# A change to a kernel

A Trainium2 kernel in raw Bass for eight cores. Each change is traced through the code before it is run; then its result is given, and at the end why.

## The inputs

From the reference program:

~~~python
D_MODEL = 1024
BATCH = 16
SEQ = 256
DEPTH = 2
DEC_BATCH = 4
DEC_SEQ = 2048
PAST_LEN = 512
GRID_W = 64
N_HEADS = 8
N_KV_HEADS = 2
HEAD_DIM = 64
GQA_GROUP = N_HEADS // N_KV_HEADS
ATTN_WIDTH = N_HEADS * HEAD_DIM
KV_WIDTH = N_KV_HEADS * HEAD_DIM
WINDOW = 128
BLOCK = 128
ROPE_BASE = 10000.0
CONV_WIDTH = 512
CHUNK = 128
GMLP_WIDTH = 1024
GMLP_GROUPS = 8
GMLP_GROUP_DIM = GMLP_WIDTH // GMLP_GROUPS
D_FF = 2816
EPS = 1e-6
NEG_INF = -1e30
N_EVEN = (DEPTH + 1) // 2
N_ODD = DEPTH // 2
N_ATTN_LAYERS = N_EVEN
EVEN_IN_WIDTH = ATTN_WIDTH + 2 * KV_WIDTH + 3 * CONV_WIDTH
kernel_name = 'hybrid_prefix_diffusion_step'
def setup_inputs(seed: int = 0) -> dict:
    key = jax.random.key(seed)
    ks = jax.random.split(key, 24)
    def nrm(k, shape, scale):
        return jax.random.normal(k, shape, jnp.float32) * scale
    D = D_MODEL
    return {
        'x_prompt': nrm(ks[0], (BATCH, SEQ, D), 1.0),
        'x_sample': nrm(ks[1], (DEC_BATCH, DEC_SEQ, D), 1.0),
        'cache_k': nrm(ks[2], (DEC_BATCH, N_ATTN_LAYERS, PAST_LEN, N_KV_HEADS, HEAD_DIM), 1.0),
        'cache_v': nrm(ks[3], (DEC_BATCH, N_ATTN_LAYERS, PAST_LEN, N_KV_HEADS, HEAD_DIM), 1.0),
        'c': nrm(ks[4], (DEC_BATCH, D), 1.0),
        'c_ctx': nrm(ks[5], (D,), 1.0),
        'ada_w': nrm(ks[6], (DEPTH, D, 6 * D), 0.5 * D ** -0.5),
        'ada_b': nrm(ks[7], (DEPTH, 6 * D), 0.02),
        'norm_mix_g': 1.0 + nrm(ks[8], (DEPTH, D), 0.05),
        'norm_ffn_g': 1.0 + nrm(ks[9], (DEPTH, D), 0.05),
        'w_in_even': nrm(ks[10], (N_EVEN, D, EVEN_IN_WIDTH), D ** -0.5),
        'q_norm_g': 1.0 + nrm(ks[11], (N_EVEN, HEAD_DIM), 0.05),
        'k_norm_g': 1.0 + nrm(ks[12], (N_EVEN, HEAD_DIM), 0.05),
        'sink_logit': nrm(ks[13], (N_EVEN, N_HEADS), 0.5),
        'short_conv_w': nrm(ks[14], (N_EVEN, 3, CONV_WIDTH), 3 ** -0.5),
        'w_out_even': nrm(ks[15], (N_EVEN, ATTN_WIDTH + CONV_WIDTH, D), (ATTN_WIDTH + CONV_WIDTH) ** -0.5),
        'w_in_odd': nrm(ks[16], (N_ODD, D, 2 * GMLP_WIDTH), D ** -0.5),
        'gmlp_norm_g': 1.0 + nrm(ks[17], (N_ODD, GMLP_WIDTH), 0.05),
        'w_spatial': nrm(ks[18], (N_ODD, GMLP_GROUPS, CHUNK, CHUNK), 0.5 * CHUNK ** -0.5),
        'b_spatial': 1.0 + nrm(ks[19], (N_ODD, GMLP_GROUPS, CHUNK), 0.1),
        'w_out_odd': nrm(ks[20], (N_ODD, GMLP_WIDTH, D), GMLP_WIDTH ** -0.5),
        'w_up': nrm(ks[21], (DEPTH, D, 2 * D_FF), D ** -0.5),
        'ffn_conv_w': nrm(ks[22], (DEPTH, 3, 2 * D_FF), 3 ** -0.5),
        'w_down': nrm(ks[23], (DEPTH, D_FF, D), D_FF ** -0.5),
    }
~~~

## The kernel

This version passes the check below. Parts that the changes do not touch are left out, as marked.

~~~python
import math
from collections import Counter, deque, namedtuple
from contextlib import ExitStack
import numpy as np
import concourse.bass as bass
import concourse.mybir as mybir
from concourse.bass_utils import run_bass_kernel_spmd
F32 = mybir.dt.float32
BF16 = mybir.dt.bfloat16
U8 = mybir.dt.uint8
AF = mybir.ActivationFunctionType
ALU = mybir.AluOpType
# ... lines 13 to 16 left out
NFC = 22
NS_IN = 1281
NPR = 256
XW = 1672
C_SA = 1
C_SB = 771
# ... lines 23 to 37 left out
SB = Tok("sb", C_SB, 385, 0)
# ... lines 39 to 60 left out
class Queue:
# ... lines 62 to 64 left out
    def wait_ge(self, sem, value):
        if value > self.seen.get(sem.name, 0):
            self.seen[sem.name] = value
            self.e.wait_ge(sem, value)
FIRST_PIECES = """
# ... lines 70 to 74 left out
    fa4 ma6 r fa3 ma5 ma7 c01 r q23 fa6 Sb q22 v20 r c21 fa7 mb2 mb0 w c21 mb3 fb0 mb4 fa5 vx1 fb2 qx4 mb1 r fb1
    c21 mb5 mb6 fb3 fb5 fb6 vx0 mb7 v21 fb7 fb4 c12 c12 vp0 c12 v22 c13 c13 qp0 w qp2 r qp3 *k c13 qp1 c02 qp4
# ... lines 77 to 89 stand in the diff
    f25 ma2 f26 g0 g1 sb0 u07 f27 g2 ma0 G0 fa0 Sb g3 u10 u11 G1 ma1 G2 fa2 fa1 ma3 g4 ma5 ma4 u12 fa3 fa4 fa5
    u13 ma6 mb2 u14 u15 ma7 u16 u17 fa7 o00 o01 fa6 o02 G3 mb0 fb0 o03 fb2 mb1 g5 G4 mb6 o04 mb5 o05 o06 o07 sA0
    u20 u21 fb6 fb5 fb1 mb4 sA1 mb3 fb4 u22 g6 u23 u24 G5 g7 u25 fb3 mb7 fb7 g8 SA u26 mA4 u27 mA0 fA4 mA5 G6
    fA0 mA1 o10 o11 g9 up0 mA3 fA5 mA2 fA1 fA2 fA3 o12 up1 G7 up2 up3 up4 G8 o13 o14 mA7 fA7 mA6 ga fA6 o15 gb
    up5 o16 up6 up7 G9 o17 o20 sB0 Ga o21 gc x U h5 Gb o22 o23 sB1 Gc o24 o25 SB mB0 o26 o27 mB2 op0 op1 op2 op3
    mB1 op4 fB1 fB0 op5 mB3 op6 fB3 op7 mB4 fB2 fB4 mB5 mB6 mB7 fB6 fB7 fB5
# ... lines 96 to 101 left out
Dup = namedtuple("Dup", "n what dst src cols at")
# ... lines 103 to 109 left out
Vu = namedtuple("Vu", "n sx c0 nt vb pblk bank h")
Cv = namedtuple("Cv", "n part j wi bank h")
# ... lines 112 to 118 stand in the diff
DnLd = namedtuple("DnLd", "l q slot load free")
Up = namedtuple("Up", "n l j jj slot load c0 nc off bg bv h prev free")
UpEnd = namedtuple("UpEnd", "prev free")
Dn = namedtuple("Dn", "n l o tok slot load lo st bank acts")
Ug = namedtuple("Ug", "n o tok bank load h")
Ga = namedtuple("Ga", "n c0 b0 b1 load h")
Gb = namedtuple("Gb", "n c0 m b0 b1 u")
Mark = namedtuple("Mark", "what")
Store = namedtuple("Store", "n o tok dx")
Warm = namedtuple("Warm", "n l bank load")
Unit = namedtuple("Unit", "i it q0 qn qw ki nk cached kc0 vb kn mk masked q qp")
# ... lines 130 to 133 left out
    def __init__(self, l, which, tok, xin, sq, rs, ring, sq_eng, pieces, mul, fin, dst="hT", dbase=None):
        self.l = l
        self.which = which
# ... lines 137 to 158 left out
def order():
    steps = []
    count = Counter()
    def add(kind, *fields):
        st = kind(*fields)
        steps.append(st)
        return st
# ... lines 166 to 168 left out
    free = deque(range(8))
    def bank():
        b = free.popleft()
        free.append(b)
        return b
# ... lines 174 to 220 left out
        st = add(Sq, num("sq_" + nm.sq_eng), nm, nm.sq_eng, piece * w, piece * w + w)
# ... lines 222 to 241 left out
        assert tm not in tm_open and nm.n is not None
# ... lines 243 to 256 left out
    def norm(nm, at=0, sq_step=1, sum_lag=2, mul_lag=2, step=1.0, fin_lag=1, name=None, after=None):
# ... lines 258 to 272 left out
        end = m + fin_lag
# ... lines 274 to 277 left out
        st = add(Dup, num("dup"), what, dst, src, n, at)
# ... lines 279 to 330 left out
    def v_unit(sx, c0, nt, vb, name, pblk=None):
# ... lines 332 to 339 left out
        assert not any(parts[o] for o in parts if o != (j, wi))
# ... lines 341 to 344 left out
        kind, a, b = word[0], word[1:2], word[2:3]
# ... lines 346 to 390 left out
    free = deque((6, 7))
# ... lines 392 to 397 left out
    units = []
    it_of = {}
    masked = 0
    for blk in (0, 1, "p00", "p01", "p10", "p11", 2, 3, 4, 5, 6, 7, 8, 9):
        it = it_of[blk] = len(it_of)
# ... lines 403 to 410 left out
        for kb, mk in ((blk - 1, 0), (blk, None), (blk + 1, 1)):
# ... lines 412 to 416 left out
        for ki, (cached, kc0, vb, kn, mk) in enumerate(kbs):
            masked += 2 * (mk is not None)
            units.append(Unit(len(units), it, kcol(blk) if blk < 9 else 1155, 32 if blk == 9 else 128, 1 if blk == 9 else 128,
                              ki, len(kbs), cached, kc0, vb, kn, mk, masked, q, 5 if blk == 9 else 0))
    NU = len(units)
# ... lines 422 to 428 left out
    def oproj(l, tok, o, load, att, dup_need=0):
        st = add(Op, num("op"), l, tok, o, bank(), load, att, dup_need)
        x_at[tok.name] = ("o_x", st.n + 1)
# ... lines 432 to 437 stand in the diff
            i = at["u"]
            if i < NU:
                add(AtS, units[i])
# ... lines 441 to 457 stand in the diff
            if a == "m":
                assert count["cv"] == 16 and not any(parts.values())
                dup("mix", 768, 770, 1, "mix768", (16, 0, 0))
            else:
                assert at["o1"] == KC
# ... lines 463 to 468 stand in the diff
            at["o" + a] += 1
        elif kind == "s":
            assert at["o0" if a == "A" else "o1"] == KC
# ... lines 472 to 483 left out
        else:
# ... lines 485 to 490 stand in the diff
    acts = {}
    dn_load = Counter()
    dn_used = Counter()
    def down(l, ps, o, tok, slot, load, lo, st_, wis):
        need = tuple(max(acts[l, ps, j, wi] for wi in wis) for j in range(NFC))
        st = add(Dn, num("dn"), l, o, tok, slot, load, lo, st_, bank(), need)
        x_at[tok.name] = ("d_x", st.n + 1)
# ... lines 498 to 536 left out
    def c_norm(l, which, tok, name, dbase=None):
        return Norm(l, which, tok, name, "sq1", "rs1", TM3, "act", 4, "p", "a", "hT", dbase)
    def ffn_norms(l, which, toks, at=0):
# ... lines 540 to 583 left out
        kind, a, b = word[0], word[1:2], word[2:3]
# ... lines 585 to 653 left out
def build():
    nc = bass.Bass("TRN2", target_bir_lowering=False)
    def din(name, shape):
        return nc.dram_tensor(name, list(shape), F32, kind="ExternalInput")
    def dout(name, shape):
        return nc.dram_tensor(name, list(shape), F32, kind="ExternalOutput")
# ... lines 660 to 665 left out
    d_cv = din("cv", [128, 4, 2, 64])
# ... lines 667 to 680 left out
    d_cst = din("consts", [128, 2, 128])
    d_msk = din("masks", [128, 2, 512])
# ... lines 683 to 688 left out
    def norm_of(l, which, tok):
        return next(nm for nm in norms if nm.l == l and nm.which == which and nm.tok is tok)
# ... lines 691 to 694 left out
    ops0 = max(st.n + 1 for st in steps if type(st) is Op and st.l == 0)
    j0_parts = max(3 * st.n + 3 for st in steps if type(st) is Cv and st.j == 0)
    j1_parts = max(3 * st.n + 3 for st in steps if type(st) is Cv and st.j == 1)
    es = ExitStack()
    with es:
        es.enter_context(nc.sbuf_tensor("arena", [128, USABLE], U8))
# ... lines 701 to 707 stand in the diff
        l_x = {f"x{i}": sem(f"l_x{i}") for i in range(5)}
        l_x0b = sem("l_x0b")
        l_ada = {n: sem(f"l_ada_{n}") for n in ("f0", "f1", "f2", "f3", "a", "b")}
        l_cj = [sem(f"l_cj{i}") for i in range(3)]
        l_kc, l_vc, l_msk, l_gvn, l_bsp, l_wst = (sem(f"l_{n}") for n in ("kc", "vc", "msk", "gvn", "bsp", "wst"))
        l_s = {f"S{i}": sem(f"l_slab{i}") for i in range(3)}
        l_up = [sem(f"l_up{i}") for i in range(4)]
        l_dn = [sem(f"l_down{i}") for i in range(2)]
# ... lines 716 to 731 stand in the diff
        tiles = {}
        def place(name, shape, off, dt=BF16):
# ... lines 734 to 736 left out
            assert off % 32 == 0 and off + size <= USABLE, (name, off, size)
            tiles[name] = nc.alloc_sbuf_tensor_at(name, list(shape), dt, offset=BASE + off)
            return tiles[name]
        at = [0]
        def al(name, shape, dt=F32):
            size = 4 if dt is F32 else 2
            for n in shape[1:]:
                size *= n
            t = place(name, shape, at[0], dt)
            at[0] += -(-size // 32) * 32
            return t
        xT = al("xT", [128, KC, XW])
        hT = al("hT", [128, KC, XW], BF16)
        small = al("small", [128, 448])
# ... lines 751 to 763 stand in the diff
        part = {}
        o_ = 0
        for nm, shp in (("cond", (KC, 2)), ("adab", (2, 48)), ("gmix", (2, KC)), ("gffn", (2, KC)), ("qkg", (4,)),
                        ("scw", (4, 3)), ("fcw", (2, 2 * NFC, 3)), ("sink", (2, 4))):
            n = math.prod(shp)
            v = small[:, o_:o_ + n]
# ... lines 770 to 775 left out
        cond, adab, qkg, scw, fcw, sink = (part[n] for n in ("cond", "adab", "qkg", "scw", "fcw", "sink"))
# ... lines 777 to 779 left out
        def pb(name, shape, off, dt=F32):
            return place(name, shape, PB + off, dt)
# ... lines 782 to 789 left out
        w_up = [sl(f"w_up{i}", [128, KC, 512], 8192 * i) for i in range(4)]
        for i in range(4):
# ... lines 792 to 802 stand in the diff
        knf = pb("knf", [128, 512], 47840)
        pb("tm3", [128, 385], 47840)
        vst = pb("vst", [128, 4, 128], 49888)
        qk_sq = [pb(f"qk_sq{i}", [128, 512], 51936 + 7008 * i, BF16) for i in range(2)]
        qk_rs = [pb(f"qk_rs{i}", [128, 512], 52960 + 7008 * i) for i in range(2)]
        qk_t2 = [pb(f"qk_t2{i}", [128, 386], 55008 + 7008 * i) for i in range(2)] + [sl("qk_t22", [128, 386], 37984, F32)]
# ... lines 809 to 815 stand in the diff
            pb(f"tmx{i}", [128, 385], 65952 + 1568 * i)
        for i in range(3):
# ... lines 818 to 850 left out
        def tensor_program(e):
            pe = Queue(e)
            drained = [()] * 8
            def open_bank(b):
                for s, v in drained[b]:
                    pe.wait_ge(s, v)
            def mm8(out, lhs, rhs):
                for k in range(KC):
                    ins = e.matmul(out, lhs(k), rhs(k), start=(k == 0), stop=(k == KC - 1))
# ... lines 860 to 864 left out
            def norm_sum(st):
# ... lines 866 to 868 left out
                if nm.paired:
                    pe.wait_ge(n_acc, nm.adds)
                    for k in range(2):
                        ins = e.matmul(ps[:, st.bank, 0:n], ones_bf[:, :], tiles[nm.sq][:, k, 0:n], start=(k == 0), stop=(k == 1))
                for sq in (() if nm.paired else nm.parts):
                    pe.wait_ge(n_sqa if sq.eng == "act" else n_sqp, sq.n + 1)
                    for k in range(sq.k0, sq.k1):
                        ins = e.matmul(ps[:, st.bank, 0:n], ones_bf[:, :], tiles[nm.sq][:, k, 0:n],
# ... lines 877 to 879 left out
            def modulation(st):
# ... lines 881 to 884 left out
                for fc in range(4):
                    ins = mm8(ps[:, st.bank, 2 * fc:2 * fc + 2], lambda k: w[:, k, fc * 128:(fc + 1) * 128], lambda k: scb[:, k, :])
# ... lines 887 to 929 left out
            def v_unit(st):
# ... lines 931 to 937 left out
            def conv(st):
# ... lines 939 to 946 left out
                drained[st.bank] = (((c_m, st.n + 1),), ((c_p, st.n + 1),), ((c_o, st.n + 1),))[st.part]
            def scores(st):
# ... lines 949 to 956 left out
                for h in range(2):
                    open_bank(2 * (u.i % 2) + h)
                    hs = slice(64 * h, 64 * h + 64)
                    out = ps[0:u.kn, 2 * (u.i % 2) + h, 0:4 * u.qn].rearrange("p (a c) -> p a c", a=4)
                    ins = e.matmul(out, kt[hs, u.kc0:u.kc0 + u.kn], mixT[hs, 0:4, u.q0:u.q0 + u.qn], start=True, stop=True)
                    drained[2 * (u.i % 2) + h] = ((s_ex, u.i + 1),)
                ins.then_inc(s_z, 1)
            def values(st):
                u = st.u
                if u.i == 0:
                    pe.wait_ge(v_cp, total["v"])
                    pe.wait_ge(a_sink, 1)
                if u.cached:
                    pe.wait_ge(l_vc, 32)
# ... lines 971 to 1007 stand in the diff
                else:
                    pe.wait_ge(gb_u, st.att)
                    src = uT
                mm8(flat(ps[:, st.bank], st.tok), lambda k: S[slot][:, k, st.o * 128:(st.o + 1) * 128],
                    lambda k: cols(src, k, st.tok)).then_inc(o_z, 1)
                drained[st.bank] = ((o_x, st.n + 1),)
            def up(st):
                pe.wait_ge(l_up[st.slot], 16 * st.load)
                wait_h(st.h)
                for half, b in ((0, st.bg), (1, st.bv)):
                    w0 = half * 256 + st.jj * 128
                    open_bank(b)
                    mm8(ps[:, b, 0:st.nc + 2], lambda k: w_up[st.slot][:, k, w0:w0 + 128],
                        lambda k: hT[:, k, st.c0 - 1:st.c0 + st.nc + 1]).then_inc(up_z, 1)
                    drained[b] = ((up_d, 4 * st.n + 3 + half),)
            def down(st):
# ... lines 1024 to 1026 left out
                for k in range(NFC):
# ... lines 1028 to 1032 left out
                    ins = e.matmul(flat(ps[:, st.bank], st.tok), wdn[st.l][st.slot][:, k, oo * 128:(oo + 1) * 128], rhs,
                                   start=(k == 0), stop=(k == NFC - 1))
                ins.then_inc(dn_z, 1)
                drained[st.bank] = ((d_x, st.n + 1),)
            def u_group(st):
# ... lines 1038 to 1040 left out
                mm8(flat(ps[:, st.bank], st.tok), lambda k: S["S1"][:, k, st.o * 128:(st.o + 1) * 128],
                    lambda k: cols(hT, k, st.tok)).then_inc(ug_z, 1)
                drained[st.bank] = ((ug_g, st.n + 1),)
            def g_values(st):
                pe.wait_ge(l_s["S0"], 16 * st.load)
                wait_h(st.h)
                for half, b in ((0, st.b0), (1, st.b1)):
                    open_bank(b)
                    mm8(ps[:, b, :], lambda k: hT[:, k, st.c0:st.c0 + 128],
                        lambda k: S["S0"][:, k, half * 512:(half + 1) * 512]).then_inc(ga_z, 1)
                    drained[b] = ((ga_g, 2 * st.n + half + 1),)
            def g_mix(st):
                pe.wait_ge(l_wst, 16)
                pe.wait_ge(ga_v, st.n + 1)
                for gh, b in ((0, st.b0), (1, st.b1)):
                    open_bank(b)
                    for gg in range(4):
                        g = 4 * gh + gg
                        ins = e.matmul(ps[:, b, gg * 128:gg * 128 + st.m], vn[st.n % 2][:, g * 128:(g + 1) * 128],
                                       wst[:, g, 0:st.m], start=True, stop=True)
# ... lines 1061 to 1067 stand in the diff
        def scalar_program(e):
            acts = Queue(e)
            def norm_square(st):
# ... lines 1071 to 1078 left out
                if nm.sq == "sq1":
                    acts.wait_ge(ad_z, b_ads)
                    if nm.which == 1 and nm.l == 1:
                        acts.wait_ge(o_z, total["op"])
                elif nm.sq == "sqg":
                    acts.wait_ge(dn_z, total["dn"] // 2)
                    acts.wait_ge(up_a, total["up"] // 2)
# ... lines 1086 to 1101 left out
            def norm_finish(st):
# ... lines 1103 to 1111 left out
                e.activation(tiles[nm.dst][:, k, nm.dbase:nm.dbase + n], tiles[st.mul.tm][:, 0:n], AF.Identity,
                             bias=mod_ap(nm.l, 3 * nm.which, k, nm.tok.cond),
                             scale=gmod[:, nm.l, nm.which, k:k + 1, nm.tok.cond]).then_inc(h_act, 1)
            def qk_main(st):
# ... lines 1116 to 1120 left out
                e.copy(qk_zb[st.buf][:, 0:n], z).then_inc(q_zb, 1)
            def qk_rest(st):
# ... lines 1123 to 1127 left out
                e.activation(rs, ps[:, st.ss, 0:n], AF.Ln, bias=epst[:, 0:1], scale=1.0 / 64).then_inc(q_ln, 1)
                acts.wait_ge(q_ln, q.n + 1)
                e.activation(rs, rs, AF.Exp, scale=-0.5).then_inc(q_rs, 1)
# ... lines 1131 to 1135 left out
            def qkp_rest(st):
# ... lines 1137 to 1141 left out
                e.activation(rs, ps[:, st.ss, :], AF.Ln, bias=epst[:, 0:1], scale=1.0 / 64).then_inc(qp_ln, 1)
                acts.wait_ge(qp_ln, q.n + 1)
# ... lines 1144 to 1151 stand in the diff
                m_, a_ = cv_m[st.n % 2], cv_a[st.n % 2]
                if st.part == 0:
                    acts.wait_ge(c_z, 3 * st.n + 1)
                    acts.wait_ge(c_d, 2 * (st.n - 2) + 2)
                    e.copy(m_[:, 0:n + 2], ps[:, st.bank, 0:n + 2]).then_inc(c_m, 1)
                elif st.part == 1:
                    acts.wait_ge(l_small, 16)
                    acts.wait_ge(c_p, st.n + 1)
                    acts.wait_ge(c_o, st.n - 1)
                    e.activation(a_[:, 0:n], m_[:, 1:n + 1], AF.Identity, scale=scw[:, st.j, 1:2]).then_inc(c_a, 1)
            def exps(st):
# ... lines 1163 to 1165 left out
                    acts.wait_ge(qp_o, total["qp"])
                acts.wait_ge(s_z, u.i + 1)
# ... lines 1168 to 1173 stand in the diff
                e.activation(g, g, AF.Silu).then_inc(up_s, 1)
            def up(st):
                n = st.nc
                for half, b in ((0, st.bg), (1, st.bv)):
                    acts.wait_ge(up_z, 2 * st.n + half + 1)
                    acts.wait_ge(up_a, st.n - 2)
                    e.activation(tf[st.l][2 * (st.n % 3) + half][:, 0:n], ps[:, b, 1:n + 1], AF.Identity,
                                 scale=fcw[:, st.l, NFC * half + st.j, 1:2]).then_inc(up_c, 1)
                if st.prev is not None:
                    silu(st.prev)
            def up_end(st):
                silu(st.prev)
            def u_group(st):
                acts.wait_ge(ug_z, st.n + 1)
                e.activation(cols(uT, st.o, st.tok), flat(ps[:, st.bank], st.tok), AF.Gelu_apprx_tanh).then_inc(ug_g, 1)
            def g_values(st):
                g = gv[st.n % 2]
                for half, b in ((0, st.b0), (1, st.b1)):
                    acts.wait_ge(ga_z, 2 * st.n + half + 1)
                    acts.wait_ge(ga_v, st.n - 1)
                    e.activation(g[:, half * 512:(half + 1) * 512], ps[:, b, :], AF.Gelu_apprx_tanh).then_inc(ga_g, 1)
                acts.wait_ge(ga_g, 2 * st.n + 2)
                acts.wait_ge(ga_r, 3 * st.n + 1)
                e.activation(junk[:, :], g[:, :], AF.Square, accum_out=ssq[st.n % 4][:, 0:1]).then_inc(ga_s, 1)
# ... lines 1198 to 1208 stand in the diff
        def vector_program(e):
            dve = Queue(e)
            def norm_mul(st):
# ... lines 1212 to 1224 left out
                e.tensor_tensor(tiles[st.tm][:, 0:n], x_of(nm)[:, k, nm.tok.c0:nm.tok.c0 + n], tiles[nm.rs][:, 0:n],
                                ALU.mult).then_inc(m_dve, 1)
# ... lines 1227 to 1269 left out
            def qkp_rest(st):
# ... lines 1271 to 1277 left out
                else:
                    dve.wait_ge(h_act, q.h[0])
                    dve.wait_ge(h_dve, q.h[1])
                    e.scalar_tensor_tensor(knf[:, :], ps[:, q.bank, :], qkg[:, gc:gc + 1], rs[:, :],
                                           ALU.mult, ALU.mult).then_inc(qp_o, 1)
            def v_unit(st):
                if st.pblk is not None:
                    dve.wait_ge(v_cp, st.n + 1)
                    e.tensor_copy(vst[0:st.nt, st.pblk, :], ps[0:st.nt, st.bank, 0:128]).then_inc(v_st, 1)
            def conv(st):
                c0, n = WIN[st.wi]
                m_, a_ = cv_m[st.n % 2], cv_a[st.n % 2]
                if st.part == 1:
                    dve.wait_ge(c_z, 3 * st.n + 2)
                    dve.wait_ge(c_m, st.n + 1)
                    e.tensor_tensor(m_[:, 0:n + 2], ps[:, st.bank, 0:n + 2], m_[:, 0:n + 2], ALU.mult).then_inc(c_p, 1)
                elif st.part == 2:
                    dve.wait_ge(c_p, st.n + 1)
                    dve.wait_ge(c_a, st.n + 1)
                    e.scalar_tensor_tensor(a_[:, 0:n], m_[:, 0:n], scw[:, st.j, 0:1], a_[:, 0:n], ALU.mult, ALU.add).then_inc(c_d, 1)
                    dve.wait_ge(c_d, 2 * st.n + 1)
                    e.scalar_tensor_tensor(a_[:, 0:n], m_[:, 2:n + 2], scw[:, st.j, 2:3], a_[:, 0:n], ALU.mult, ALU.add).then_inc(c_d, 1)
                    dve.wait_ge(c_z, 3 * st.n + 3)
                    dve.wait_ge(c_d, 2 * st.n + 2)
                    e.tensor_tensor(mixT[:, 4 + st.j, c0:c0 + n], ps[:, st.bank, 1:n + 1], a_[:, 0:n], ALU.mult).then_inc(c_o, 1)
            def mask(st):
                u = st.u
                if u.mk is None:
                    return
                dve.wait_ge(s_ex, u.i + 1)
                dve.wait_ge(l_msk, 16)
# ... lines 1309 to 1334 stand in the diff
                if st.l == 1:
                    dve.wait_ge(h_dup, st.dup)
                xo = cols(xT, st.o, st.tok)
                e.scalar_tensor_tensor(xo, flat(ps[:, st.bank], st.tok), mod_ap(st.l, 2, st.o, st.tok.cond), xo,
                                       ALU.mult, ALU.add).then_inc(o_x, 1)
            def up(st):
                n = st.nc
                for tap, first in ((0, True), (2, False)):
                    for half, b in ((0, st.bg), (1, st.bv)):
# ... lines 1344 to 1346 left out
                        else:
                            dve.wait_ge(up_d, 4 * st.n + half + 1)
                        e.scalar_tensor_tensor(t, ps[:, b, tap:n + tap], fcw[:, st.l, NFC * half + st.j, tap:tap + 1], t,
                                               ALU.mult, ALU.add).then_inc(up_d, 1)
            def down(st):
                dve.wait_ge(dn_z, st.n + 1)
# ... lines 1353 to 1356 left out
                e.scalar_tensor_tensor(xo, flat(ps[:, st.bank], st.tok), mod_ap(st.l, 5, st.o, st.tok.cond), xo,
                                       ALU.mult, ALU.add).then_inc(d_x, 1)
            def g_values(st):
                dve.wait_ge(ga_r, 3 * st.n + 3)
                dve.wait_ge(l_gvn, 16)
                dve.wait_ge(gb_z, 2 * (st.n - 1))
                e.scalar_tensor_tensor(vn[st.n % 2][:, :], gv[st.n % 2][:, :], ssq[st.n % 4][:, 1:2], gvn[:, :],
                                       ALU.mult, ALU.mult).then_inc(ga_v, 1)
            def g_mix(st):
                dve.wait_ge(l_bsp, 16)
                for gh, b in ((0, st.b0), (1, st.b1)):
                    dve.wait_ge(gb_z, 2 * st.n + gh + 1)
                    dve.wait_ge(gb_u, 2 * (st.n - 2) + gh + 1)
                    t = tg[2 * (st.n % 2) + gh][:, :].rearrange("p (a c) -> p a c", a=4)[:, :, 0:st.m]
                    e.tensor_tensor(t, ps[:, b, :].rearrange("p (a c) -> p a c", a=4)[:, :, 0:st.m],
                                    bsp[:, gh * 4:gh * 4 + 4, 0:st.m], ALU.add).then_inc(gb_t, 1)
            def mark(st):
                if st.what == "inproj":
                    dve.wait_ge(ad_z, 4)
                    e.memset(mixT[:, :, 1156:1158], 0.0).then_inc(v_init, 1)
            e.memset(epst[:, :], EPS)
            e.memset(nhalf[:, :], -0.5)
            e.memset(ones_bf[:, :], 1.0)
            e.memset(bones_bf[0:64, 0:64], 1.0)
# ... lines 1381 to 1387 stand in the diff
            dve.wait_ge(l_small, 16)
# ... lines 1389 to 1395 stand in the diff
        def gpsimd_program(e):
            pool = Queue(e)
            def norm_square(st):
# ... lines 1399 to 1405 left out
                e.tensor_tensor(tiles[nm.sq][:, st.k0:st.k1, 0:n], xv, xv, ALU.mult).then_inc(n_sqp, 1)
# ... lines 1407 to 1516 left out
            def product(st, free):
# ... lines 1518 to 1520 left out
                pool.wait_ge(up_d, 4 * st.n + 4)
                t = tf[st.l][2 * (st.n % 3):2 * (st.n % 3) + 2]
                n = st.nc
                e.tensor_tensor(act[st.l][:, st.j, st.off:st.off + n], t[0][:, 0:n], t[1][:, 0:n], ALU.mult).then_inc(up_a, 1)
            def up(st):
                if st.prev is not None:
                    product(st.prev, st.free)
            def up_end(st):
                product(st.prev, st.free)
            def g_values(st):
                q = ssq[st.n % 4]
                pool.wait_ge(ga_v, st.n - 3)
                e.memset(q[:, 0:1], 0.0).then_inc(ga_r, 1)
                pool.wait_ge(ga_s, st.n + 1)
                e.tensor_scalar(q[:, 0:1], q[:, 0:1], 1.0 / D, EPS, ALU.mult, ALU.add).then_inc(ga_r, 1)
                pool.wait_ge(ga_r, 3 * st.n + 2)
                e.tensor_tensor(q[:, 1:2], q[:, 0:1], nhalf[:, 0:1], ALU.pow).then_inc(ga_r, 1)
            def g_mix(st):
                pool.wait_ge(ug_g, st.u)
                for gh in range(2):
                    pool.wait_ge(gb_t, 2 * st.n + gh + 1)
                    t = tg[2 * (st.n % 2) + gh][:, :].rearrange("p (a c) -> p a c", a=4)[:, :, 0:st.m]
                    uv = uT[:, gh * 4:gh * 4 + 4, st.c0:st.c0 + st.m]
                    e.tensor_tensor(uv, uv, t, ALU.mult).then_inc(gb_u, 1)
# ... lines 1545 to 1557 stand in the diff
                    e.dma_start(w_cj[1][:, :, :], cnv_src[:, 3]).then_inc(l_cj[1], 16)
                elif st.what == "gmlp":
                    pool.wait_ge(dn_z, 32)
                    e.dma_start(wst[:, :, :], d_wst.ap()).then_inc(l_wst, 16)
                elif st.what == "zeros":
                    pool.wait_ge(ga_z, 2 * total["ga"])
                    pool.wait_ge(ug_z, total["ug"])
# ... lines 1565 to 1570 left out
            e.dma_start(rmat_bf[:, :], d_cst.ap()[:, 0, :]).then_inc(l_rmat, 16)
# ... lines 1572 to 1574 left out
            for c in (0, 1, 2, 3, 5):
                e.dma_start(w_qkv[:, c, :, :], qkv_src[:, c]).then_inc(l_qkv[c], 16)
# ... lines 1577 to 1583 stand in the diff
            e.dma_start(xT[:, :, 771:1156], d_x2.ap()).then_inc(l_x["x2"], 16)
            e.dma_start(x_sx[:, :, :], d_x4.ap()).then_inc(l_x["x4"], 16)
            e.dma_start(xT[:, :, 1158:1671], d_x3.ap()).then_inc(l_x["x3"], 16)
            do = {Sq: norm_square, SqAdd: square_sum, Mul: norm_mul, Dup: dup, AdLd: ada_load, Qr: qk_rest, Qpr: qkp_rest, Slab: slab, UpLd: up_load,
                  DnLd: down_load, Up: up,
                  UpEnd: up_end, Ga: g_values, Gb: g_mix, Mark: mark}
# ... lines 1590 to 1592 left out
        def sync_program(e):
            sp = Queue(e)
            def store(st):
                sp.wait_ge(d_x, st.dx)
# ... lines 1597 to 1602 left out
            def mark(st):
# ... lines 1604 to 1606 left out
                elif st.what == "gmlp":
                    sp.wait_ge(dn_z, 32)
# ... lines 1609 to 1640 left out
def _consts():
    ident = np.eye(128, dtype=np.float32)
    rmat = np.zeros((128, 128), np.float32)
# ... lines 1644 to 1654 left out
    masks = np.stack([np.tile(m_prev, (1, 4)), np.tile(m_next, (1, 4))], axis=1)
# ... lines 1656 to 1674 left out
def kernel(x_prompt, x_sample, cache_k, cache_v, c, c_ctx, ada_w, ada_b, norm_mix_g, norm_ffn_g,
# ... lines 1676 to 1683 left out
    cst, masks = _consts()
# ... lines 1685 to 1713 left out
    sink = np.broadcast_to(f(sink_logit)[0].reshape(1, 8), (128, 8))
# ... lines 1715 to 1731 left out
    for core in range(8):
# ... lines 1733 to 1743 left out
        small = np.zeros((128, 448), np.float32)
# ... lines 1745 to 1762 left out
    nk = np.zeros((16, 1, NPR, 2, 64), np.float32)
# ... lines 1764 to 1777 left out
~~~

## The check

Each version is built for the chip and then run in the instruction-level simulator with its race detector on. The run must end, and the outputs must be finite and agree with the reference within bounds. A version can fail by a data race, a semaphore race, a deadlock, NaN or inf, wrong values, a read of memory that it has not written, or a refusal by the build. The simulator fills memory that was never written with NaN and refuses most reads of bytes that still belong to an earlier tile. The race detector takes semaphore waits and drains, with what follows from them, as order. Queue order serves between TensorE's matmuls and transposes, except in the row-tile case below; on another engine it does not order a compute instruction's write after an earlier compute instruction's read, whatever the distance. It also counts as data races, when nothing orders them, two engines on one PSUM bank and 32-partition quadrant, reads included; two matmuls from different row tiles of one tiling mode into one bank and quadrant; and two Pool instructions in which different Q7 cores both read or both write the same 16 partitions, the cores being counted from each operand's start partition. A wait on an engine's compute instruction covers its earlier compute instructions. Most reads of SBUF or PSUM bytes last written under another tensor's name are refused, padding included.

## Change 1, to the kernel above

~~~diff
--- before.py
+++ after.py
@@ -77,13 +77,13 @@
     c02 r r c02 vp1 c03 *3 c03 r r c03 *z c22 c22 w c22 c23 c23 c23 vp2 vp3
     """
 ATTENTION_PIECES = """
-    u c30 u c30 c30 u p u c31 u c31 p u p c31 p u wb p p u u t u p u c32 u c32 p u p c32 p p u u p p wa u u p t p c33
-    u c33 p p t u c33 u p u p t u xm u p u p wb t u p t u p u wa op0 u p op1 u p p p op2 u U0 p u op3 p u p op4 u p u
-    op5 p u t U1 p p u op6 op7 u u o00 p u o01 o02 p t p wb u u p o03 p u p u o04 u p u p u o05 p p p t u wa u o06 u
-    u p p p u o07 sA2 wb p u u u t p u o10 p sA1 p p sA0 p o11 o12 u sA3 u o13 u p u p SA p p o14 t u u o15 u mA0 p
-    wa u p mA1 p o16 p u fA1 p u mA2 fA0 o17 xx u fA2 mA4 mA3 u p fA4 p fA3 u mA5 p u u mA7 mA6 p fA6 fA7 wb sB1 t u
-    p p u p u sB0 p u u fA5 p t u p sB2 u sB3 u p p p wa p SB t o20 o21 o22 o23 mB0 o24 mB1 o25 fB0 o26 fB1 mB2 o27
-    mB3 Wb fB2 mB4 fB4 mB5 fB3 mB7 mB6 fB5 fB6 fB7
+    u c30 u c30 c30 u p u c31 u c31 p u p c31 p u wb p p u u u p u c32 u c32 p u p c32 p p u u p p wa u u p p
+    c33 u c33 p p u c33 u p u p u xm u p u p wb u p u p u wa op0 u p op1 u p p p op2 u U0 p u op3 p u p op4 u p
+    u op5 p u U1 p p u op6 op7 u u o00 p u o01 o02 p p wb u u p o03 p u p u o04 u p u p u o05 p p p u wa u o06 u
+    u p p p u o07 sA2 wb p u u u p u o10 p sA1 p p sA0 p o11 o12 u sA3 u o13 u p u p SA p p o14 u u o15 u mA0 p
+    wa u p mA1 p o16 p u fA1 p u mA2 fA0 o17 xx u fA2 mA4 mA3 u p fA4 p fA3 u mA5 p u u mA7 mA6 p fA6 fA7 wb sB1
+    u p p u p u sB0 p u u fA5 p u p sB2 u sB3 u p p p wa p SB o20 o21 o22 o23 mB0 o24 mB1 o25 fB0 o26 fB1 mB2
+    o27 mB3 Wb fB2 mB4 fB4 mB5 fB3 mB7 mB6 fB5 fB6 fB7
     """
 MIXER_PIECES = """
     s20 s21 u00 u01 u02 S2 sa0 sa1 m21 m22 f22 m20 u03 f21 f20 u04 m25 u05 u06 m24 m23 sb1 f23 f24 m26 m27 Sa
@@ -112,7 +112,7 @@
 AtS = namedtuple("AtS", "u")
 AtE = namedtuple("AtE", "u")
 AtP = namedtuple("AtP", "u")
-AtT = namedtuple("AtT", "u bank")
+AtN = namedtuple("AtN", "u")
 Op = namedtuple("Op", "n l tok o bank load att dup")
 UpLd = namedtuple("UpLd", "l h slot load free")
 Slab = namedtuple("Slab", "slot what load")
@@ -432,6 +432,11 @@
     beside = {"A": Norm(0, 1, SA0, "sa0", "sq0", "rs0_0", TM3, "act", 4, "d", "d"), "B": Norm(0, 1, SA1, "sa1", "sq0", "rs0_0", TM3, "act", 4, "d", "d")}
     projected = {"0": (SA0, it_of[2]), "1": (SA1, it_of[5]), "2": (SB, it_of[9]), "p": (PP, it_of["p11"])}
     at = Counter()
+    def normalise():
+        u = units[at["p"] - 1]
+        if at["p"] and u.ki == u.nk - 1 and at["t"] == u.it:
+            add(AtN, u)
+            at["t"] += 1
     def attend(word):
         kind, a, b = word[0], word[1:2], word[2:3]
         if kind == "u":
@@ -441,17 +446,14 @@
             if 0 < i <= NU:
                 add(AtE, units[i - 1])
             at["u"] += 1
+            normalise()
         elif kind == "p":
             assert at["p"] <= at["u"] - 2
             u = units[at["p"]]
-            assert u.ki > 0 or at["t"] >= u.it - 1
+            if u.ki == 0:
+                normalise()
             add(AtP, u)
             at["p"] += 1
-        elif kind == "t":
-            u = next(u for u in units if u.it == at["t"] and u.ki == u.nk - 1)
-            assert u.i < at["p"]
-            add(AtT, u, bank())
-            at["t"] += 1
         elif kind == "c":
             conv_part(a, b)
         elif kind == "x":
@@ -463,6 +465,8 @@
                 dup("x", 770, 768, 1, "x770", x_at["sa1"])
         elif kind == "o":
             tok, it = projected[a]
+            if at["t"] == it:
+                normalise()
             assert at["t"] > it and not any(parts.values())
             oproj(0, tok, int(b), woe, it + 1, H["mix768"][2] if a == "1" else 0)
             assert at["o" + a] == int(b)
@@ -485,6 +489,7 @@
             up_at[0, int(a)] = half_slab(0, int(a))
     for word in ATTENTION_PIECES.split():
         attend(word)
+    normalise()
     assert "b" not in ad_in and at["t"] == len(it_of) and "x770" in H and all(at["o" + a] == KC for a in projected)
     free = deque((6, 7, 0, 1, 2, 3, 4, 5))
     x_at["p0"] = x_at["p1"] = x_at["p"]
@@ -701,7 +706,7 @@
         ps = es.enter_context(nc.psum_tensor("ps_b", [128, 8, 512], F32))
         def sem(name):
             return es.enter_context(nc.semaphore(name))
-        l_small, l_rmat, l_ident = (sem(f"l_{n}") for n in ("small", "rmat", "ident"))
+        l_small, l_rmat = (sem(f"l_{n}") for n in ("small", "rmat"))
         l_qkv = [sem(f"l_qkv{i}") for i in range(6)]
         l_cos = [sem(f"l_cos{i}") for i in range(2)]
         l_sin = [sem(f"l_sin{i}") for i in range(2)]
@@ -716,16 +721,16 @@
         st_nk, st_nv, st_y = sem("st_nk"), sem("st_nv"), sem("st_y")
         n_sum, ad_z, q_z, q_ss, q_rot, qp_z, qp_ss, v_z, c_z = (
             sem(n) for n in ("n_sum", "ad_z", "q_z", "q_ss", "q_rot", "qp_z", "qp_ss", "v_z", "c_z"))
-        s_z, p_z, t_z, o_z, up_z, dn_z, ug_z, ga_z, gb_z = (
-            sem(n) for n in ("s_z", "p_z", "t_z", "o_z", "up_z", "dn_z", "ug_z", "ga_z", "gb_z"))
+        s_z, p_z, o_z, up_z, dn_z, ug_z, ga_z, gb_z = (
+            sem(n) for n in ("s_z", "p_z", "o_z", "up_z", "dn_z", "ug_z", "ga_z", "gb_z"))
         a_cond, a_sink, n_sqa, n_ln, n_rs, h_act, q_sq, q_zb, q_ln, q_rs, qp_sq, qp_ln, qp_rs, v_cp, c_m, c_a = (
             sem(n) for n in ("a_cond", "a_sink", "n_sqa", "n_ln", "n_rs", "h_act", "q_sq", "q_zb", "q_ln", "q_rs",
                              "qp_sq", "qp_ln", "qp_rs", "v_cp", "c_m", "c_a"))
         s_ex, up_c, up_s, ug_g, ga_g, ga_s = (sem(n) for n in ("s_ex", "up_c", "up_s", "ug_g", "ga_g", "ga_s"))
         v_init, v_qkg, m_dve, h_dve, q_t2, q_t3, qp_o, v_st, c_p, c_d, c_o, ad_m, ad_g = (
             sem(n) for n in ("v_init", "v_qkg", "m_dve", "h_dve", "q_t2", "q_t3", "qp_o", "v_st", "c_p", "c_d", "c_o", "ad_m", "ad_g"))
-        s_mk, p_den, p_on, t_c, o_x, up_d, d_x, ga_v, gb_t = (
-            sem(n) for n in ("s_mk", "p_den", "p_on", "t_c", "o_x", "up_d", "d_x", "ga_v", "gb_t"))
+        s_mk, p_ln, p_rec, p_on, o_x, up_d, d_x, ga_v, gb_t = (
+            sem(n) for n in ("s_mk", "p_ln", "p_rec", "p_on", "o_x", "up_d", "d_x", "ga_v", "gb_t"))
         g_init, n_sqp, n_acc, m_pool, h_dup, q_add, q_out, qp_k, up_a, ga_r, gb_u = (
             sem(n) for n in ("g_init", "n_sqp", "n_acc", "m_pool", "h_dup", "q_add", "q_out", "qp_k", "up_a", "ga_r", "gb_u"))
         by_name = {x.name: x for x in (o_x, d_x, o_z, up_z, dn_z, ug_z, ga_z)} | l_x
@@ -751,13 +756,13 @@
         ones_bf = al("ones_bf", [128, 128], BF16)
         bones_bf = al("bones_bf", [128, 128], BF16)
         rmat_bf = al("rmat_bf", [128, 128], BF16)
-        ident_bf = al("ident_bf", [128, 128], BF16)
         scb = al("scb", [128, KC, 2], BF16)
         modv = al("modv", [128, 2, 48, 2])
         gmod = al("gmod", [128, 2, 2, KC, 2])
         epst = al("epst", [128, 1])
         nhalf = al("nhalf", [128, 1])
-        srow = al("srow", [4, 2, 4, 65], BF16)
+        srow = al("srow", [4, 2, 4], BF16)
+        sden = al("sden", [4, 2, 128], BF16)
         ssq = [al(f"ssq{i}", [128, 2]) for i in range(4)]
         SL = at[0]
         PB = SL + 49152
@@ -792,11 +797,9 @@
             ada_w[f"f{i}"] = pb(f"ada_f{i}", [128, KC, 512], 8192 * i, BF16)
         mixT = pb("mixT", [128, KC, XW], 0, BF16)
         KT = pb("KT", [128, 1804], 26752, BF16)
-        V1 = pb("V1", [128, 15, 2, 65], 30368, BF16)
-        KcT = pb("KcT", [128, 512], 34272, BF16)
-        Vc = pb("Vc", [128, 4, 2, 65], 35296, BF16)
+        VV = pb("VV", [128, 40, 64], 30368, BF16)
+        KcT = pb("KcT", [128, 512], 77952, BF16)
         masks = pb("masks", [128, 2, 512], 36352, BF16)
-        den = [pb(f"den{i}", [128, 2, 4], 38400 + 32 * i) for i in range(2)]
         pb("sq0", [128, KC, 385], 38528, BF16)
         for i in range(2):
             pb(f"rs0_{i}", [128, 385], 44704 + 1568 * i)
@@ -809,7 +812,7 @@
         qk_t3 = [pb(f"qk_t3{i}", [128, 386], 56576 + 7008 * i) for i in range(2)]
         qk_zb = [pb(f"qk_zb{i}", [128, 386], 58144 + 7008 * i, BF16) for i in range(2)]
         PT = [pb(f"PT{i}", [128, 2, 512], 51936 + 2048 * i, BF16) for i in range(4)]
-        ON = [pb(f"ON{i}", [128, 4, 2, 64], 60128 + 1024 * i, BF16) for i in range(2)]
+        rec = [pb(f"rec{i}", [128, 512], 60128 + 2048 * i) for i in range(2)]
         cv_m = [pb(f"cv_m{i}", [128, 456], 65952 + 3648 * i) for i in range(2)]
         cv_a = [pb(f"cv_a{i}", [128, 456], 67776 + 3648 * i) for i in range(2)]
         for i in range(4):
@@ -971,37 +974,24 @@
                 pe.wait_ge(s_ex, u.i + 1)
                 if u.mk is not None:
                     pe.wait_ge(s_mk, u.masked)
-                vt = Vc if u.cached else V1
                 pt = PT[u.i % 4]
                 for h in range(2):
-                    b = 4 + h
+                    b, vb = 4 + h, 2 * u.vb + h + (31 if u.cached else 1)
                     if u.ki == 0:
                         open_bank(b)
-                        e.matmul(ps[0:u.qn, b, 0:260], ones_bf[0:4, 0:u.qn],
-                                 srow[0:4, h, :, :].rearrange("p g c -> p (g c)"), start=True, stop=False, skip_group_check=True)
+                        e.matmul(ps[:, b, 0:4 * u.qn].rearrange("p (g c) -> p g c", g=4), sden[0:4, h, :],
+                                 srow[0:4, h, :].unsqueeze(2).to_broadcast([4, 4, u.qn]), start=True, stop=False)
                         drained[b] = ((p_on, 2 * u.it + h + 1),)
-                    for g in range(4):
-                        ins = e.matmul(ps[0:u.qn, b, g * 65:(g + 1) * 65], pt[0:u.kn, h, g * u.qn:(g + 1) * u.qn],
-                                       vt[0:u.kn, u.vb, h, :], start=False, stop=(u.ki == u.nk - 1 and g == 3),
-                                       skip_group_check=True)
+                    v = VV[0:u.kn, vb:40:39 - vb, :] if h == 0 else VV[0:u.kn, 0:vb + 1:vb, :]
+                    ins = e.matmul(ps[:, b, 0:4 * u.qn], v, pt[0:u.kn, h, 0:4 * u.qn],
+                                   start=False, stop=(u.ki == u.nk - 1))
                 ins.then_inc(p_z, 1)
-            def turn(st):
-                u = st.u
-                open_bank(st.bank)
-                pe.wait_ge(l_ident, 16)
-                pe.wait_ge(p_on, 2 * u.it + 2)
-                tv = ps[:, st.bank, :].bitcast(BF16)
-                for c in range(4):
-                    ins = e.transpose(tv[:, c * 128:c * 128 + u.qn],
-                                      ON[u.it % 2][0:u.qn, c, :, :].rearrange("p h d -> p (h d)"), ident_bf[0:u.qn, 0:u.qn])
-                ins.then_inc(t_z, 1)
-                drained[st.bank] = ((t_c, u.it + 1),)
             def project(st):
                 slot = "S0" if st.l == 0 else "S2"
                 open_bank(st.bank)
                 pe.wait_ge(l_s[slot], 16 * st.load)
                 if st.l == 0:
-                    pe.wait_ge(t_c, st.att)
+                    pe.wait_ge(p_on, 2 * st.att)
                     pe.wait_ge(c_o, total["cv"])
                     pe.wait_ge(h_dup, st.dup)
                     src = mixT
@@ -1061,7 +1051,7 @@
                     ins.then_inc(gb_z, 1)
                     drained[b] = ((gb_t, 2 * st.n + gh + 1),)
             do = {Warm: warm, Sum: norm_sum, Ad: modulation, Qk: qk_main, Qr: qk_rest, Qp: qkp_main, Qpr: qkp_rest, Vu: v_unit, Cv: conv,
-                  AtS: scores, AtP: values, AtT: turn, Op: project, Up: up, Dn: down, Ug: u_group, Ga: g_values, Gb: g_mix}
+                  AtS: scores, AtP: values, Op: project, Up: up, Dn: down, Ug: u_group, Ga: g_values, Gb: g_mix}
             for st in steps:
                 if type(st) in do:
                     do[type(st)](st)
@@ -1144,8 +1134,8 @@
                 e.activation(rs, rs, AF.Exp, scale=-0.5).then_inc(qp_rs, 1)
             def v_unit(st):
                 acts.wait_ge(v_z, st.n + 1)
-                acts.wait_ge(g_init, 2)
-                e.copy(V1[0:st.nt, st.vb, :, 0:64],
+                acts.wait_ge(g_init, 1)
+                e.copy(VV[0:st.nt, 2 * st.vb + 1:2 * st.vb + 3, :],
                        ps[0:st.nt, st.bank, 0:128].rearrange("p (h d) -> p h d", h=2)).then_inc(v_cp, 1)
             def conv(st):
                 c0, n = WIN[st.wi]
@@ -1168,6 +1158,16 @@
                 acts.wait_ge(p_z, u.i - 3)
                 b = 2 * (u.i % 2)
                 e.activation(PT[u.i % 4][0:u.kn, :, 0:4 * u.qn], ps[0:u.kn, b:b + 2, 0:4 * u.qn], AF.Exp).then_inc(s_ex, 1)
+            def normalise(st):
+                u = st.u
+                r = rec[u.it % 2]
+                acts.wait_ge(p_z, u.i + 1)
+                acts.wait_ge(p_on, 2 * (u.it - 1))
+                for h in range(2):
+                    o, d = slice(64 * h, 64 * h + 64), slice(64 - 64 * h, 128 - 64 * h)
+                    e.activation(r[o, 0:4 * u.qn], ps[d, 4 + h, 0:4 * u.qn], AF.Ln).then_inc(p_ln, 1)
+                    acts.wait_ge(p_ln, 2 * u.it + h + 1)
+                    e.activation(r[o, 0:4 * u.qn], r[o, 0:4 * u.qn], AF.Exp, scale=-1.0).then_inc(p_rec, 1)
             def silu(prev):
                 acts.wait_ge(up_d, 4 * prev.n + 3)
                 g = tf[prev.l][2 * (prev.n % 3)][:, 0:prev.nc]
@@ -1198,11 +1198,11 @@
             def mark(st):
                 if st.what == "sink":
                     acts.wait_ge(v_init, 1)
-                    e.activation(srow[0:1, :, :, 64], sink[0:1, :, :], AF.Exp).then_inc(a_sink, 1)
+                    e.activation(srow[0:1, :, :], sink[0:1, :, :], AF.Exp).then_inc(a_sink, 1)
             acts.wait_ge(l_small, 16)
             e.activation(scb[:, :, :], cond, AF.Silu).then_inc(a_cond, 1)
             do = {Sq: norm_square, Sum: norm_root, Fin: norm_finish, Qk: qk_main, Qr: qk_rest, Qp: qkp_main, Qpr: qkp_rest,
-                  Vu: v_unit, Cv: conv, AtE: exps, Up: up, UpEnd: up_end, Ug: u_group, Ga: g_values, Mark: mark}
+                  Vu: v_unit, Cv: conv, AtE: exps, AtN: normalise, Up: up, UpEnd: up_end, Ug: u_group, Ga: g_values, Mark: mark}
             for st in steps:
                 if type(st) in do:
                     do[type(st)](st)
@@ -1309,26 +1309,15 @@
                 pt = PT[u.i % 4]
                 for h in range(2):
                     e.tensor_tensor(pt[0:u.kn, h, :], pt[0:u.kn, h, :], masks[0:u.kn, u.mk, :], ALU.mult).then_inc(s_mk, 1)
-            def values(st):
+            def normalise(st):
                 u = st.u
-                if u.ki < u.nk - 1:
-                    return
-                dn, on = den[u.it % 2], ON[u.it % 2]
-                dve.wait_ge(p_z, u.i + 1)
                 for h in range(2):
-                    b = 4 + h
-                    ov = ps[0:u.qn, b, 0:260].rearrange("p (g c) -> p g c", g=4)
-                    e.reciprocal(dn[0:u.qn, h, :], ov[:, :, 64]).then_inc(p_den, 1)
-                    dve.wait_ge(p_den, 2 * u.it + h + 1)
-                    dve.wait_ge(t_z, u.it - 1)
-                    e.tensor_tensor(on[0:u.qn, :, h, :], ov[:, :, 0:64],
-                                    dn[0:u.qn, h, :].unsqueeze(2).to_broadcast([u.qn, 4, 64]), ALU.mult).then_inc(p_on, 1)
-            def turn(st):
-                u = st.u
-                dve.wait_ge(t_z, u.it + 1)
-                tv = ps[:, st.bank, :].bitcast(BF16)
-                e.tensor_copy(mixT[:, 0:4, u.q0:u.q0 + u.qw],
-                              tv[:, 0:512].rearrange("p (a c) -> p a c", a=4)[:, :, 0:u.qw]).then_inc(t_c, 1)
+                    o = slice(64 * h, 64 * h + 64)
+                    dve.wait_ge(p_z, u.i + 1)
+                    dve.wait_ge(p_rec, 2 * u.it + h + 1)
+                    e.tensor_tensor(mixT[o, 0:4, u.q0:u.q0 + u.qw],
+                                    ps[o, 4 + h, 0:4 * u.qn].rearrange("p (g c) -> p g c", g=4)[:, :, 0:u.qw],
+                                    rec[u.it % 2][o, 0:4 * u.qn].rearrange("p (g c) -> p g c", g=4)[:, :, 0:u.qw], ALU.mult).then_inc(p_on, 1)
             def project(st):
                 dve.wait_ge(o_z, st.n + 1)
                 dve.wait_ge(ad_m, ad_done[st.l, 2, st.o // 4])
@@ -1381,7 +1370,10 @@
             e.memset(bones_bf[0:64, 64:128], 0.0)
             e.memset(bones_bf[64:128, 0:64], 0.0)
             e.memset(bones_bf[64:128, 64:128], 1.0)
-            e.memset(srow[:, :, :, :], 0.0)
+            e.memset(srow[:, :, :], 0.0)
+            e.memset(sden[:, :, :], 0.0)
+            e.memset(sden[:, 0, 64:128], 1.0)
+            e.memset(sden[:, 1, 0:64], 1.0)
             for cz in (0, 1157, 1414):
                 e.memset(hT[:, :, cz:cz + 1], 0.0)
             e.memset(hT[:, :, 1671:1672], 0.0).then_inc(v_init, 1)
@@ -1389,7 +1381,7 @@
             for ci in (0, 2):
                 e.tensor_scalar(qkg[:, ci:ci + 1], qkg[:, ci:ci + 1], 0.125, None, ALU.mult).then_inc(v_qkg, 1)
             do = {Mul: norm_mul, Fin: norm_finish, Ad: modulation, Gain: gains, Qk: qk_main, Qr: qk_rest, Qpr: qkp_rest, Vu: v_unit, Cv: conv, AtE: mask,
-                  AtP: values, AtT: turn, Op: project, Up: up, Dn: down, Ga: g_values, Gb: g_mix, Mark: mark}
+                  AtN: normalise, Op: project, Up: up, Dn: down, Ga: g_values, Gb: g_mix, Mark: mark}
             for st in steps:
                 if type(st) in do:
                     do[type(st)](st)
@@ -1545,13 +1537,12 @@
             def mark(st):
                 if st.what == "inproj":
                     pool.wait_ge(ad_z, 4)
-                    e.memset(V1[:, :, :, :], 1.0).then_inc(g_init, 1)
-                    e.memset(Vc[:, :, :, :], 1.0).then_inc(g_init, 1)
+                    e.memset(VV[:, :, :], 1.0).then_inc(g_init, 1)
                 elif st.what == "cache":
-                    pool.wait_ge(g_init, 2)
+                    pool.wait_ge(g_init, 1)
                     e.dma_start(KcT[:, :], d_ck.ap()).then_inc(l_kc, 16)
                     for h in range(2):
-                        e.dma_start(Vc[:, :, h, 0:64], d_cv.ap()[:, :, h, :]).then_inc(l_vc, 16)
+                        e.dma_start(VV[:, 31 + h:39:2, :], d_cv.ap()[:, :, h, :]).then_inc(l_vc, 16)
                     e.dma_start(masks[:, :, :], d_msk.ap()).then_inc(l_msk, 16)
                 elif st.what == "conv3":
                     pool.wait_ge(c_z, j1_parts)
@@ -1577,7 +1568,6 @@
             e.dma_start(xT[:, :, 385:769], d_x1.ap()).then_inc(l_x["x1"], 16)
             e.dma_start(w_cj[1][:, :, :], cnv_src[:, 1]).then_inc(l_cj[1], 16)
             e.dma_start(w_cj[0][:, :, :], cnv_src[:, 0]).then_inc(l_cj[0], 16)
-            e.dma_start(ident_bf[:, :], d_cst.ap()[:, 1, :]).then_inc(l_ident, 16)
             e.dma_start(cosT[:, 384:NS_IN], d_cos.ap()[:, 384:NS_IN]).then_inc(l_cos[1], 16)
             e.dma_start(sinT[:, 384:NS_IN], d_sin.ap()[:, 384:NS_IN]).then_inc(l_sin[1], 16)
             e.dma_start(w_cj[2][:, :, :], cnv_src[:, 2]).then_inc(l_cj[2], 16)
~~~

### Trace

1. Hunks in order.
- ATTENTION_PIECES loses its `t` words. `AtT` (with a bank) becomes `AtN`, emitted by `normalise()`.
- `l_ident`, `t_z`, `p_den` and `t_c` go. `p_ln` and `p_rec` arrive.
- `ident_bf` goes. `srow` shrinks to [4,2,4] and `sden` [4,2,128] is new.
- `V1` and `Vc` become `VV` [128,40,64]. `KcT` moves to PB+77952. `den` and `ON` become `rec` [128,512] F32, two of them at 60128.
- TensorE: the seed and the value matmuls now write 128 partitions of banks 4 and 5. `turn` goes, and `project` waits on `p_on`.
- ScalarE: V copies go into `VV`. New Ln and Exp go into `rec`. The sink write becomes `srow[0:1]`.
- VectorE: one multiply per head into `mixT`, plus new start-up memsets of `sden`.
- GpSimd: one `VV` memset, and V-cache DMAs into blocks 31 to 38.

2. Schedule.
- `normalise()` emits when `units[p-1]` is the last key block of iteration `at["t"]`. The `p` branch calls it whenever `u.ki == 0`, so iteration k's AtN precedes the first AtP of k+1.
- For k = 0 → 1, PE opens bank 4 with `p_on` ≥ 1. ScalarE and VectorE meet AtN(0) earlier in their streams.
- AtN on ScalarE waits `p_z` ≥ u.i+1 from an AtP already emitted. That AtP waits `s_ex` u.i+1. The assert `at["p"] <= at["u"] - 2` puts its AtE earlier in the stream too.
- The last iteration is closed by the `normalise()` in the `o` branch, ahead of `o20`. No cycle appears.
- Dropping `bank()` only shifts the 6/7 rotation, and `drained` follows it.

3. `VV` indices.
- Uncached: `2*vb+h+1`, vb 0 to 14, gives blocks 1 to 30. Cached: `2*vb+h+31`, vb 0 to 3, gives 31 to 38. Blocks 0 and 39 stay ones.
- h=0 slices `vb:40:39-vb`. For vb=1 that is 1 and 39; for 37 it is 37 and 39.
- h=1 slices `0:vb+1:vb`. For 2 that is 0 and 2; for 38 it is 0 and 38.
- Both give 2×64 = 128 columns. h=0 puts values on partitions 0-63 and sums on 64-127; h=1 swaps them.
- `VV[:, 31+h:39:2, :]` has four blocks for each h, matching `d_cv`. The DMAs and the ScalarE copies wait `g_init` ≥ 1. PE waits all `v_cp`, and `l_vc` 32 for cached units. The bytes are written under this name first.

4. Does the seed reach the right rows? `sden[:,0,64:128]` and `sden[:,1,0:64]` are ones, and `srow` row 0 holds exp(sink) with rows 1 to 3 zero. The sum partitions receive exp(sink) and the value partitions receive 0. Output is 4*128 = 512 fp32, one bank. `start=True` stands on the first matmul of the bank only, and every later matmul covers the same columns, so accumulation holds. On blk 9, qn = 32 gives 128 columns and qw = 1 is stored.

5. PSUM sharing.
- Ln reads bank 4+h on the sum half. The VectorE multiply reads the other half after `p_rec` ≥ 2*it+h+1, which follows that Ln.
- While ScalarE reads bank 5, VectorE may read bank 4: different banks.
- PE reopens a bank only on `p_on` 2*it+h+1, which follows both readers.
- Operands are legal: ScalarE moves 64 partitions from start 64 to 0 or back, and the VectorE multiply has one PSUM input.

6. `rec` reuse. Iteration it waits `p_on` ≥ 2*(it-1), all of iteration it-2. At it=2 that is 2, both multiplies of iteration 0. The in-place Exp waits `p_ln` 2*it+h+1: counts 1, 2, then 3, 4. Closed.

7. `mixT` overwrite. Scores read q from the columns later overwritten. The multiply waits `p_z` ≥ u.i+1, incremented on TensorE after those score matmuls. `project` waits `p_on` 2*(it+1), matching two increments per iteration.

8. Placement.
- `VV` spans 30368 to 35488, below `masks` at 36352. It overlays `ada_f3`, and the memset waits `ad_z` ≥ 4.
- `rec` spans 60128 to 64224 over part of `qk_rs1`, all of `qk_t21` and part of `qk_t31`. The exps wait lines are partly left out.
- Whether PB+77952 has an earlier tenant, and the value of USABLE, are in left-out lines; nothing is concluded there.

9. Start-up memsets on VectorE:
`e.memset(sden[:, :, :], 0.0)`
`e.memset(sden[:, 0, 64:128], 1.0)`
`e.memset(sden[:, 1, 0:64], 1.0)`
- Per partition the first writes bytes 0 to 511. The second writes 128 to 255 and the third 256 to 383. Both lie inside the first, with another value.
- Is there a wait or drain between them? None is printed; the three lines are adjacent. The first increment comes later, on the `hT` memset at column 1671, as `v_init`. It orders ScalarE and then PE (through `a_sink`) behind all of them, but not the memsets among themselves.
- Does queue order serve? The detector's order is semaphore waits and drains, with queue order granted to TensorE. The Trainium skill's VectorE page warns that the drain between consecutive ops is a start gap and no data-visibility fence, and that it does not make a same-engine read-after-write safe. It measures a read after a write; for a write after a write it does not say. Different partition quadrants cannot hold the next op back here, since every start is partition 0.
- The neighbouring `bones_bf` memsets are four disjoint rectangles, so they pose no such pair. The `srow` zeroing is overwritten by ScalarE only after `v_init`. The new `sden` pair is the only overlapping write pair seen with nothing between.

10. Weighing. The schedule, indices, bank handoffs and arithmetic close by printed lines. The overlapping `sden` memsets stand at the very start, on every schedule, and have no wait. The forecast is a data race reported on `sden` before any attention work. The remaining doubt is whether the detector counts back-to-back writes of one engine as ordered. If so, the riskiest places left are `KcT` at 77952 and `rec` over the `qk_` buffers.

Verdict before the run: it fails with a data race (chance of passing: 30 in 100).

### Result

The version was refused by the build.

~~~text
AssertionError: matmul: the stationary operand (lhsT) lowers to [[2560, 128], [2432, 2], [1, 64]], which must be a [K, M] pattern with exactly one free dimension (got 3 dims including the partition dim); slice or rearrange lhsT so its free dims merge (the compiler back end: "RHS AP can only have one free dimension")
  line 1617, in build: @block.tensor
  line 1619, in _: tensor_program(e)
  line 1057, in tensor_program: do[type(st)](st)
  line 986, in values: ins = e.matmul(ps[:, b, 0:4 * u.qn], v, pt[0:u.kn, h, 0:4 * u.qn],
~~~

## Trying a fix

The message says the stationary operand keeps two free dimensions, [2432, 2] and [1, 64]. In `values`, head 0 of the first unit slices `VV[0:u.kn, vb:40:39 - vb, :]`; a 2432-element step is 38 blocks of 64, so vb is 1 and the slice takes blocks 1 and 39. Values and ones lie apart and cannot merge. The line `v = VV[...]` set this off; head 1 with any block above 1 has the same slip. A repair must put ones beside both heads' values. Storing V0, ones, V1 per key block does so: columns `h:h+2` give 128 contiguous columns. It needs 5760 + 1536 bytes from 30368, so `masks` keeps one of its four identical 128-column copies. The overlapping `sden` memsets of step 9 are made disjoint too.

~~~diff
--- before.py
+++ after.py
@@ -798,7 +798,8 @@
         mixT = pb("mixT", [128, KC, XW], 0, BF16)
         KT = pb("KT", [128, 1804], 26752, BF16)
-        VV = pb("VV", [128, 40, 64], 30368, BF16)
+        VV = pb("VV", [128, 15, 3, 64], 30368, BF16)
+        Vc = pb("Vc", [128, 4, 3, 64], 36128, BF16)
         KcT = pb("KcT", [128, 512], 77952, BF16)
-        masks = pb("masks", [128, 2, 512], 36352, BF16)
+        masks = pb("masks", [128, 2, 128], 37664, BF16)
         pb("sq0", [128, KC, 385], 38528, BF16)
         for i in range(2):
@@ -977,5 +978,5 @@
                 pt = PT[u.i % 4]
                 for h in range(2):
-                    b, vb = 4 + h, 2 * u.vb + h + (31 if u.cached else 1)
+                    b = 4 + h
                     if u.ki == 0:
                         open_bank(b)
@@ -983,5 +984,5 @@
                                  srow[0:4, h, :].unsqueeze(2).to_broadcast([4, 4, u.qn]), start=True, stop=False)
                         drained[b] = ((p_on, 2 * u.it + h + 1),)
-                    v = VV[0:u.kn, vb:40:39 - vb, :] if h == 0 else VV[0:u.kn, 0:vb + 1:vb, :]
+                    v = (Vc if u.cached else VV)[0:u.kn, u.vb, h:h + 2, :].rearrange("p a d -> p (a d)")
                     ins = e.matmul(ps[:, b, 0:4 * u.qn], v, pt[0:u.kn, h, 0:4 * u.qn],
                                    start=False, stop=(u.ki == u.nk - 1))
@@ -1136,5 +1137,5 @@
                 acts.wait_ge(v_z, st.n + 1)
                 acts.wait_ge(g_init, 1)
-                e.copy(VV[0:st.nt, 2 * st.vb + 1:2 * st.vb + 3, :],
+                e.copy(VV[0:st.nt, st.vb, 0:3:2, :],
                        ps[0:st.nt, st.bank, 0:128].rearrange("p (h d) -> p h d", h=2)).then_inc(v_cp, 1)
             def conv(st):
@@ -1309,5 +1310,6 @@
                 pt = PT[u.i % 4]
                 for h in range(2):
-                    e.tensor_tensor(pt[0:u.kn, h, :], pt[0:u.kn, h, :], masks[0:u.kn, u.mk, :], ALU.mult).then_inc(s_mk, 1)
+                    pv = pt[0:u.kn, h, :].rearrange("p (g c) -> p g c", g=4)
+                    e.tensor_tensor(pv, pv, masks[0:u.kn, u.mk, :].unsqueeze(1).to_broadcast([u.kn, 4, 128]), ALU.mult).then_inc(s_mk, 1)
             def normalise(st):
                 u = st.u
@@ -1372,5 +1374,6 @@
             e.memset(bones_bf[64:128, 64:128], 1.0)
             e.memset(srow[:, :, :], 0.0)
-            e.memset(sden[:, :, :], 0.0)
+            e.memset(sden[:, 0, 0:64], 0.0)
+            e.memset(sden[:, 1, 64:128], 0.0)
             e.memset(sden[:, 0, 64:128], 1.0)
             e.memset(sden[:, 1, 0:64], 1.0)
@@ -1538,11 +1541,13 @@
                 if st.what == "inproj":
                     pool.wait_ge(ad_z, 4)
-                    e.memset(VV[:, :, :], 1.0).then_inc(g_init, 1)
+                    e.memset(VV[:, :, :, :], 1.0).then_inc(g_init, 1)
                 elif st.what == "cache":
                     pool.wait_ge(g_init, 1)
+                    e.memset(Vc[:, :, :, :], 1.0).then_inc(g_init, 1)
+                    pool.wait_ge(g_init, 2)
                     e.dma_start(KcT[:, :], d_ck.ap()).then_inc(l_kc, 16)
                     for h in range(2):
-                        e.dma_start(VV[:, 31 + h:39:2, :], d_cv.ap()[:, :, h, :]).then_inc(l_vc, 16)
-                    e.dma_start(masks[:, :, :], d_msk.ap()).then_inc(l_msk, 16)
+                        e.dma_start(Vc[:, :, 2 * h, :], d_cv.ap()[:, :, h, :]).then_inc(l_vc, 16)
+                    e.dma_start(masks[:, :, :], d_msk.ap()[:, :, 0:128]).then_inc(l_msk, 16)
                 elif st.what == "conv3":
                     pool.wait_ge(c_z, j1_parts)
~~~

Each stationary slice is now one run of 128 elements, with values on rows 64h to 64h+63 and sums on the others. The buffers end at 36128, 37664 and 38176, below `sq0` at 38528. The second `g_init` count orders the ones before the cache DMAs. The mask broadcast repeats the same values. The risks left are any older tenant under `KcT` at 77952 and those under `rec`, whose guards are partly left out; the refused build tested neither. Chance of passing: 66 in 100.

The patched version passed the check.

The run confirms that the patched layout builds and passes in the simulator; it was not run on a chip. It cures the fault for the check and keeps the transpose-free attention, giving up the shared blocks of ones. The try's "A repair must put ones beside both heads' values" is too strong: separate 64-column matmuls for values and ones are another shape, untried. Neither the disjoint `sden` memsets nor the second `g_init` count was tested alone.

## Why change 1 failed

The rule comes from the message: a matmul's stationary operand must be a [K, M] pattern with exactly one free dimension. Two blocks of 64 merge into one run only when they are adjacent. No unit of the failing version has that. For head 0 the block step is `39 - vb` with `vb` odd and at most 37, so at least 2; for head 1 it is `vb` itself, also at least 2.

Before the change the stationary operand was the slice of `pt`, one contiguous run, and V was the moving operand. The change swapped the two roles, which put the strided V slice under this rule.

On a chip. The build refuses this version, so no program exists and nothing reaches a chip.

The trace in hindsight. Step 3 went wrong. It listed the blocks, "1 and 39" and "37 and 39", and concluded "Both give 2×64 = 128 columns". It counted the elements of the stationary operand but not its free dimensions. Step 5 wrote "Operands are legal" after looking only at ScalarE and VectorE operands, and step 10 called the indices closed.

Other printed stationary operands keep one free dimension, such as `S[slot][:, k, st.o * 128:(st.o + 1) * 128]` and `sden[0:4, h, :]`. The strided slice of two blocks was the new kind of operand.

The forecast in step 10 rested on the overlapping `sden` memsets of step 9. The build stopped before any race could be looked for, and the patched version makes those memsets disjoint, so no run settles whether the pair would be reported. A certain build refusal also ranks before any race, which step 10 did not weigh.

To carry over. When a change gives a matmul a new stationary operand, write its pattern out as [step, count] pairs and check that the free dimensions merge into one; the right number of columns is not enough.
